# A change to a kernel

A Trainium2 kernel in raw Bass. Each change is traced through the code before it is run; then its result is given, and at the end why.

## The inputs

From the reference program:

~~~python
D_MODEL = 1024
BATCH = 1
SEQ = 512
DEPTH = 2
N_MIXERS = 2
Q_BLOCK = 128
NORM_EPS = 1e-6
FOX_HEADS = 16
FOX_HEAD_DIM = D_MODEL // FOX_HEADS
FOX_WIDTH = FOX_HEADS * FOX_HEAD_DIM
MLA_HEADS = 16
MLA_NOPE_DIM = 64
MLA_ROPE_DIM = 32
MLA_V_DIM = 64
MLA_Q_RANK = 384
MLA_KV_RANK = 256
ROPE_BASE = 10000.0
D_FF = 2816
CONV_WIDTH = 3
N_FOX_LAYERS = (DEPTH + 1) // 2
N_MLA_LAYERS = DEPTH // 2
kernel_name = 'hybrid_fox_mla_convffn_adaln'
_drawn_inputs = setup_inputs
def setup_inputs(seed: int = 0) -> dict:
    key = jax.random.key(seed)
    ks = jax.random.split(key, 20)
    D = D_MODEL
    nrm = jax.random.normal
    f32 = jnp.float32
    x = nrm(ks[0], (BATCH, SEQ, D), f32)
    c = nrm(ks[1], (BATCH, D), f32)
    ada_w = nrm(ks[2], (DEPTH, 2, D, 3 * D), f32) * D ** -0.5
    ada_b = 0.02 * nrm(ks[3], (DEPTH, 2, 3 * D), f32)
    fox_w_in = nrm(ks[4], (N_FOX_LAYERS, D, 3 * FOX_WIDTH + FOX_HEADS), f32) * D ** -0.5
    fox_w_in = fox_w_in.at[..., 3 * FOX_WIDTH:].multiply(0.1)
    fox_b_f = jnp.linspace(2.0, 6.0, FOX_HEADS, dtype=f32)[None, :] + 0.1 * nrm(ks[5], (N_FOX_LAYERS, FOX_HEADS), f32)
    fox_w_o = nrm(ks[6], (N_FOX_LAYERS, FOX_WIDTH, D), f32) * FOX_WIDTH ** -0.5
    mla_w_a = nrm(ks[7], (N_MLA_LAYERS, D, MLA_Q_RANK + MLA_KV_RANK + MLA_ROPE_DIM), f32) * D ** -0.5
    mla_g_q = 1.0 + 0.02 * nrm(ks[8], (N_MLA_LAYERS, MLA_Q_RANK), f32)
    mla_g_kv = 1.0 + 0.02 * nrm(ks[9], (N_MLA_LAYERS, MLA_KV_RANK), f32)
    mla_w_uq = nrm(ks[10], (N_MLA_LAYERS, MLA_Q_RANK, MLA_HEADS * (MLA_NOPE_DIM + MLA_ROPE_DIM)), f32) * MLA_Q_RANK ** -0.5
    mla_w_ukv = nrm(ks[11], (N_MLA_LAYERS, MLA_KV_RANK, MLA_HEADS * (MLA_NOPE_DIM + MLA_V_DIM)), f32) * MLA_KV_RANK ** -0.5
    mla_w_o = nrm(ks[12], (N_MLA_LAYERS, MLA_HEADS * MLA_V_DIM, D), f32) * (MLA_HEADS * MLA_V_DIM) ** -0.5
    ffn_w_in = nrm(ks[13], (DEPTH, D, 2 * D_FF), f32) * D ** -0.5
    ffn_conv_w = nrm(ks[14], (DEPTH, CONV_WIDTH, 2 * D_FF), f32) * CONV_WIDTH ** -0.5
    ffn_conv_b = 0.02 * nrm(ks[15], (DEPTH, 2 * D_FF), f32)
    ffn_w_out = nrm(ks[16], (DEPTH, D_FF, D), f32) * D_FF ** -0.5
    final_g = 1.0 + 0.02 * nrm(ks[17], (D,), f32)
    return {'x': x, 'c': c, 'ada_w': ada_w, 'ada_b': ada_b,
            'fox_w_in': fox_w_in, 'fox_b_f': fox_b_f, 'fox_w_o': fox_w_o,
            'mla_w_a': mla_w_a, 'mla_g_q': mla_g_q, 'mla_g_kv': mla_g_kv,
            'mla_w_uq': mla_w_uq, 'mla_w_ukv': mla_w_ukv, 'mla_w_o': mla_w_o,
            'ffn_w_in': ffn_w_in, 'ffn_conv_w': ffn_conv_w, 'ffn_conv_b': ffn_conv_b,
            'ffn_w_out': ffn_w_out, 'final_g': final_g}
def setup_inputs(seed=0):
    import zlib
    import numpy as np
    out = dict(_drawn_inputs(seed))
    spreads = {}
    factors = {'mla_g_q': 8.0, 'mla_g_kv': 8.0, 'ffn_conv_b': 3.645, 'final_g': 2.886}
    for name, (base, spread) in spreads.items():
        noise = np.random.default_rng([zlib.crc32(name.encode()), seed]).standard_normal(out[name].shape)
        drawn = base * np.exp(spread * noise) if base else spread * noise
        out[name] = jnp.asarray(drawn.astype(out[name].dtype))
    for name, factor in factors.items():
        out[name] = (out[name] * factor).astype(out[name].dtype)
    return out
~~~

## The kernel

This version passes the check below. Parts that the changes do not touch are left out, as marked.

~~~python
from contextlib import ExitStack
import numpy as np
import concourse.bass as bass
from concourse import mybir
F32 = mybir.dt.float32
F32R = mybir.dt.float32r
BF16 = mybir.dt.bfloat16
ALU = mybir.AluOpType
ACT = mybir.ActivationFunctionType
AX = mybir.AxisListType
P = 128
D = 1024
DT = D // P
S = 512
QB = S // P
HEADS = 16
HD = 64
# ... lines 18 to 20 left out
QR, KVR = 384, 256
QRT, KVRT = QR // P, KVR // P
FF = 2816
FFT = FF // P
DOWN_K = (8, 7, 7)
SUBS = 4
MODT = 3 * DT
# ... lines 28 to 31 left out
C_F = 0
# ... lines 33 to 36 left out
C_MA = C_DOWN0 + 3 * DT
# ... lines 38 to 42 left out
C_UP, C_DOWN = (C_UP0, C_UP1), (C_DOWN0, C_DOWN1)
T_F = 0
# ... lines 45 to 48 left out
T_MA = T_DOWN0 + DT
# ... lines 50 to 53 left out
T_UP, T_DOWN = (T_UP0, T_UP1), (T_DOWN0, T_DOWN1)
U_FOX, U_MLA = 0, HEADS * QB
H_FOX, H_MLA = 0, HEADS
FOX_TR = 2 * QB + 1
MLA_TR = QB + 1
R_FOX = 0
R_MLA = R_FOX + FOX_TR * PAIRS
# ... lines 61 to 65 left out
AG = 192
AGN = 3 * D // AG
AK = DT // 2
AH = 2 * AGN
V_C = 0
V_B = V_C + DT
# ... lines 72 to 74 left out
V_ROWS = V_GKV + KVRT
# ... lines 76 to 90 left out
def build(nc, x, c, ada_w, ada_b, fox_w_in, fox_b_f, fox_w_o, mla_w_a, mla_g_q, mla_g_kv,
          mla_w_uq, mla_w_ukv, mla_w_o, ffn_w_in, ffn_conv_w, ffn_conv_b, ffn_w_out, final_g,
          rope, out):
    with ExitStack() as ctx:
        def sb(name, shape, dt):
            return ctx.enter_context(nc.sbuf_tensor(name, shape, dt))
        def sem(name):
            return ctx.enter_context(nc.semaphore(name))
        xT = sb("xT", [P, DT, S], F32)
        hh = sb("hh", [P, DT, S], F32R)
        hl = sb("hl", [P, DT, S], F32R)
        gh = sb("gh", [P, FFT * S], F32R)
        gl = sb("gl", [P, FFT * S], F32R)
# ... lines 104 to 106 left out
        tmp = sb("tmp", [P, 6, S], F32)
        ssq = sb("ssq", [P, S], F32)
        ada_buf = sb("ada_buf", [P, 2, AK, AG], F32)
        ada_acc = sb("ada_acc", [P, 3 * D], F32)
        ada_part = sb("ada_part", [P, AG], F32)
        sel = sb("sel", [P, HEADS, P], BF16)
        cum = sb("cum", [P, S], BF16)
        rope_sb = sb("rope_sb", [P, S], F32)
        ident = sb("ident", [P, P], F32)
        ident_b = sb("ident_b", [P, P], BF16)
        mask_b = sb("mask_b", [P, P], BF16)
        ones = sb("ones", [P, P], F32)
        inv_n = sb("inv_n", [P, 3], F32)
        cols = sb("cols", [P, V_ROWS], F32)
        conv = sb("conv", [P, 2, 4, 2 * FFT], F32)
# ... lines 122 to 127 stand in the diff
        nmax = sb("nmax", [P, 8], F32)
        rsum = sb("rsum", [P, 8], F32)
        rinv = sb("rinv", [P, 8], F32)
        def bank(name):
            return ctx.enter_context(nc.psum_tensor(name, [P, S], F32))
        PJ = [bank(f"pj{i}") for i in range(2)]
        SC = [bank(f"sc{i}") for i in range(2)]
        TR = [bank(f"tr{i}") for i in range(2)]
        OV = [bank(f"ov{i}") for i in range(2)]
# ... lines 137 to 160 left out
        def rotate(dve, bk, a, b, out_rows, c):
            dve.tensor_tensor(a, bk[HD:MQ, :], rope_sb[HD:MQ, :], ALU.mult).then_inc(rot, 1)
            dve.tensor_tensor(b, bk[MQ:P, :], rope_sb[MQ:P, :], ALU.mult).then_inc(rot, 1)
            dve.wait_ge(rot, c * 2 + 2)
            dve.tensor_tensor(out_rows, a, b, ALU.add).then_inc(rot_ok, 1)
# ... lines 166 to 185 left out
        conv_in = [sem(f"conv_in{i}") for i in range(2)]
        rest_in = sem("rest_in")
        consts = sem("consts")
# ... lines 189 to 201 stand in the diff
        sil = sem("sil")
        sq = sem("sq")
        ssq_s = sem("ssq_s")
# ... lines 205 to 211 left out
        h_lo = sem("h_lo")
# ... lines 213 to 237 left out
        gate_s = sem("gate_s")
        g_hi = sem("g_hi")
        g_lo = sem("g_lo")
# ... lines 241 to 249 stand in the diff
        @block.sync
        def _(sp):
            vec = stage[:, 0, :]
            for src, r0, n in ((c.rearrange("b (t q) -> (b t) q", q=P), V_C, DT),
                               (ada_b.rearrange("l s (t q) -> (l s t) q", q=P), V_B, SUBS * MODT),
                               (final_g.rearrange("(t q) -> t q", q=P), V_GF, DT),
# ... lines 256 to 262 stand in the diff
                    sp.wait_ge(w_hi, n - 1)
                    sp.wait_ge(w_lo, n - 1)
            def load(n0, kt, src, c0=0, c1=P):
                sp.dma_start(raw[:, n0 % 2, 0:kt, c0:c1], src.rearrange("(t p) n -> p t n", p=P)
                             ).then_inc(raw_in[n0 % 2], 16)
            fox = fox_w_in[0]
            load(C_F, DT, fox[:, 3 * D:3 * D + HEADS], 0, HEADS)
            load(C_F, DT, fox[:, 0:P - HEADS], HEADS, P)
            load(C_FOX, DT, fox[:, 0:P])
            sp.dma_start(bf_sb[:, :], fox_b_f.rearrange("l h -> h l")).then_inc(rest_in, 16)
            sp.dma_start(rope_sb[HD:P, :], rope).then_inc(rest_in, 16)
            for l in range(2):
                if l == 1:
                    sp.wait_ge(cols_r, 2)
                for j in range(3):
                    sp.dma_start(stage[0:2 * FFT, 1 + j, :],
# ... lines 279 to 287 stand in the diff
            with sp.Fori(0, (PAIRS - 2) // 2) as i:
                for j in range(6):
                    slot_free(i * 6 + (C_FOX + 6 + j))
                    load(C_FOX + j, DT, fox[:, bass.ds(i * (2 * P) + ((2 + j // 3) * P + (j % 3) * D), P)])
            def dense(base, src):
                with sp.Fori(0, DT // 2) as i:
                    for j in range(2):
                        slot_free(i * 2 + (base + j))
                        load(base + j, DT, src[:, bass.ds(i * (2 * P) + j * P, P)])
# ... lines 297 to 318 left out
            with sp.Fori(0, HEADS) as i:
                slot_free(i * 2 + C_MLA)
                uq = mla_w_uq[0]
                load(C_MLA, QRT, uq[:, bass.ds(i * MQ, MQ)], 0, MQ)
                load(C_MLA, QRT, uq[:, bass.ds(i * MQ + (HD + ROPE // 2), ROPE // 2)], MQ, MQ + ROPE // 2)
                load(C_MLA, QRT, uq[:, bass.ds(i * MQ + HD, ROPE // 2)], MQ + ROPE // 2, P)
                slot_free(i * 2 + (C_MLA + 1))
# ... lines 326 to 336 stand in the diff
            pool.memset(ones[:, :], 1.0).then_inc(consts, 1)
            for j, n in enumerate((D, QR, KVR)):
                pool.memset(inv_n[:, j:j + 1], 1.0 / n).then_inc(consts, 1)
            pool.memset(eps[:, :], EPS).then_inc(consts, 1)
            pool.wait_ge(pc, 1)
            pool.affine_select(out=ident[:, :], in_=ident[:, :], compare_op=ALU.not_equal, fill=1.0,
                               base=0, pattern=[[-1, P]], channel_multiplier=1).then_inc(consts, 1)
            def fetch(k, g, half):
# ... lines 345 to 356 stand in the diff
            pool.affine_select(out=ident_b[:, :], in_=ident_b[:, :], compare_op=ALU.not_equal, fill=1.0,
                               base=0, pattern=[[-1, P]], channel_multiplier=1).then_inc(pc, 1)
            pool.affine_select(out=mask_b[:, :], in_=mask_b[:, :], compare_op=ALU.is_ge, fill=MASKED,
# ... lines 360 to 362 left out
                pool.affine_select(out=sel[:, :, :], in_=sel[:, :, :], compare_op=ALU.not_equal, fill=1.0,
                                   base=-32 * part, pattern=[[-1, HEADS], [0, P]], channel_multiplier=1
                                   ).then_inc(pc, 1)
# ... lines 366 to 374 stand in the diff
                    pool.tensor_tensor(buf[:, 0:2, :], buf[:, 0:2, :], buf[:, 2:4, :], ALU.add
                                       ).then_inc(ada_step, 1)
                    pool.wait_ge(ada_step, s0 + 2)
                    if half == 0:
                        pool.tensor_tensor(ada_part[:, :], buf[:, 0, :], buf[:, 1, :], ALU.add).then_inc(ada_used, 1)
                    else:
                        pool.tensor_tensor(buf[:, 0, :], buf[:, 0, :], buf[:, 1, :], ALU.add
                                           ).then_inc(ada_step, 1)
                        pool.wait_ge(ada_step, s0 + 3)
                        pool.wait_ge(ada_used, used)
                        pool.tensor_tensor(ada_acc[:, bass.ds(g * AG, AG)], ada_part[:, :], buf[:, 0, :],
                                           ALU.add).then_inc(ada_used, 1)
                    if not last:
# ... lines 388 to 393 stand in the diff
                    fetch(k, 0, half)
                with pool.Fori(0, AGN - 1) as g:
                    group(k, g, False)
                group(k, AGN - 1, True)
        @block.scalar
        def _(act):
            def split(n0, i=0, per=0):
                kt = chunk_k(n0)
                n = i * per + n0
                act.wait_ge(raw_in[n0 % 2], landed(n0, i, per))
                if per or n0 >= 2:
# ... lines 405 to 410 stand in the diff
                act.wait_ge(mod_ok, k + 1)
                for kt in range(DT):
                    act.wait_ge(pre, DT * k + kt + 1)
                    act.activation(hh[:, kt, :], hpre[kt % 2], ACT.Identity,
                                   bias=mod[:, k, kt:kt + 1]).then_inc(h_hi, 1)
            act.wait_ge(cols_t, 1)
# ... lines 417 to 427 stand in the diff
                    act.activation(xT[:, 4 * f:4 * f + 4, t * P:(t + 1) * P], SC[f][:, :], ACT.Copy
                                   ).then_inc(x_e, 1)
            act.wait_ge(x_e, 2 * QB)
            for kt in range(DT):
# ... lines 432 to 437 stand in the diff
            act.wait_ge(ev_d, T_F + 1)
            act.activation(fga[2], fga[0], ACT.Abs).then_inc(ev_a, 1)
            act.wait_ge(ev_a, T_F + 1)
            act.activation(fga[3], fga[2], ACT.Exp, scale=-1.0).then_inc(fg_a, 1)
            act.wait_ge(fg_a, 1)
            act.activation(fga[4], fga[3], ACT.Ln, bias=ones[0:HEADS, 0:1]).then_inc(fg_a, 1)
            def fox_q(n, par):
                act.wait_ge(mm, n + 1)
                act.activation(q_tile(gh, par), PJ[pbank(0, par)][:, :], ACT.Copy, scale=FOX_SCALE
                               ).then_inc(ev_a, 1)
            def fox_k(n, par):
                act.wait_ge(mm, n + 1)
                act.activation(k_tile(gh, par), PJ[pbank(1, par)][:, :], ACT.Copy).then_inc(ev_a, 1)
            def fox_v(n, par):
                act.wait_ge(mm, n + 1)
                act.activation(vT[:, 0:S // 2], PJ[pbank(2, par)][:, 0:S // 2], ACT.Copy).then_inc(ev_a, 1)
# ... lines 454 to 463 left out
            def turned(h, b, r, bk):
                act.wait_ge(tr_r, r + 1)
                act.activation(pt_view(gh, h, b), TR[bk][:, 0:(b + 1) * P].rearrange("p (k q) -> p k q", q=P),
                               ACT.Copy).then_inc(tr_hi, 1)
            def o_take(h, t, hd):
                act.wait_ge(pv, hd + 1)
                rows = slice(h * HD, (h + 1) * HD)
                act.activation(tile(gh, t)[rows, :], OV[h][rows, :], ACT.Copy).then_inc(o_hi, 1)
            def fox_step(i, s, fill, nxt):
# ... lines 473 to 481 left out
                if s < 16 and u == 2:
                    act.wait_ge(tr_r, R + (FOX_TR * j + 2))
                    act.activation(v_all(gh), TR[(FOX_TR * j + 1) % 2][:, :], ACT.Copy).then_inc(tr_hi, 1)
# ... lines 485 to 524 left out
            def mlp(l, norm_n):
                C, T = C_UP[l], T_UP[l]
                def pair(i, par, nxt):
                    m = i * 2 + par
                    for side, y in ((0, tmp[:, par, :]), (1, tmp[:, 2 + par, :])):
                        j = 2 * par + side
                        split_after(C + j, i, 4, nxt)
                        f = m + side * FFT
                        act.activation(y, PJ[(T + j) % 2][:, :], ACT.Identity, bias=ccol(l, 3, f),
                                       scale=ccol(l, 2, f)).then_inc(ev_a, 1)
                    act.wait_ge(ev_d, i * 4 + (T + 2 * par + 1))
                    act.activation(tmp[:, par, :], tmp[:, par, :], ACT.Silu).then_inc(silu_s, 1)
# ... lines 537 to 542 stand in the diff
                    pair(FFT // 2 - 1, par, 4 * (FFT // 2 - 1))
                C, T = C_DOWN[l], T_DOWN[l]
                def down(i, nxt):
                    for j in range(6):
                        if nxt is not None and C + nxt + j + 2 >= C_END:
                            act.wait_ge(mm, C + nxt + j + 1)
                        else:
                            split_after(C + j, i, 6, nxt)
# ... lines 551 to 561 left out
            for j in range(QRT + KVRT + 1):
                act.wait_ge(mm, C_MA + j + 1)
                split(C_MA + j + 2)
                if j < QRT + KVRT:
                    done = SSQ_END[N_CQ - 1] + 1 + j + (1 if j >= QRT else 0)
                    if j > 0:
                        act.wait_ge(ssq_s, done - (1 if j == QRT else 0))
                    act.activation(tmp[:, 5, :], PJ[(T_MA + j) % 2][:, :], ACT.Square).then_inc(ev_a, 1)
# ... lines 570 to 577 left out
            for j in range(QRT + KVRT):
                act.wait_ge(cn_pre, j + 1)
                act.activation(hh[:, j, :], tmp[:, j, :], ACT.Copy).then_inc(cn_hi, 1)
            def mla_nope(n_q):
                act.wait_ge(mm, n_q + 1)
                act.activation(rot1[0:HD, :], PJ[T_MLA % 2][0:HD, :], ACT.Copy).then_inc(nope, 1)
# ... lines 584 to 588 left out
            def mla_take_kv(par, n_kv):
                act.wait_ge(mm, n_kv + 1)
                act.activation(k_tile(gh, par)[0:HD, :], PJ[(T_MLA + 1) % 2][0:HD, :], ACT.Copy).then_inc(k_hi, 1)
                act.activation(vT[0:HD, :], PJ[(T_MLA + 1) % 2][HD:P, :], ACT.Copy).then_inc(ev_a, 1)
# ... lines 593 to 624 left out
            with act.Fori(1, last) as t:
# ... lines 626 to 629 left out
            dense(C_MLAO, T_MLAO, 5)
            norm(5)
# ... lines 632 to 643 stand in the diff
                return ap.bitcast(F32)
            def split(n0, i=0, per=0):
                kt = chunk_k(n0)
                dve.wait_ge(w_hi, i * per + (n0 + 1))
                dve.tensor_tensor(wl[:, n0 % 2, 0:kt, :], raw[:, n0 % 2, 0:kt, :],
                                  f32(wh[:, n0 % 2, 0:kt, :]), ALU.subtract).then_inc(w_lo, 1)
            def split_after(n0, i, per, nxt):
                if nxt is None:
                    split(n0 + 2, i, per)
                elif nxt + n0 + 2 < C_END:
# ... lines 654 to 660 stand in the diff
                                  ).then_inc(mod_ok, 1)
            def norm(n):
                dve.wait_ge(dev, n + 1)
                if n:
                    dve.wait_ge(diag_s, n)
                dve.reciprocal(stat[:, 1, :], stat[:, 0, :]).then_inc(rstd, 1)
                dve.wait_ge(rstd, n + 1)
                for b in range(QB):
                    ins = dve.tensor_scalar(diag[:, b * P:(b + 1) * P], ident[:, :], stat[:, 1, b:b + 1],
                                            None, ALU.mult)
                ins.then_inc(diag_s, 1)
            def modulated(k, norm_n):
                dve.wait_ge(mod_ok, k + 1)
                dve.wait_ge(rb, norm_n + 1)
                def low(kt):
                    dve.wait_ge(h_hi, DT * k + kt + 1)
                    dve.scalar_tensor_tensor(out=hl[:, kt, :], in0=hpre[kt % 2], scalar=mod[:, k, kt:kt + 1],
                                             in1=f32(hh[:, kt, :]), op0=ALU.add, op1=ALU.subtract
                                             ).then_inc(h_lo, 1)
                for kt in range(DT):
                    if kt >= 2:
                        dve.wait_ge(h_lo, DT * k + kt - 1)
                    dve.scalar_tensor_tensor(out=hpre[kt % 2], in0=xT[:, kt, :],
                                             scalar=mod[:, k, DT + kt:DT + kt + 1], in1=OV[1][:, :],
                                             op0=ALU.mult, op1=ALU.mult).then_inc(pre, 1)
# ... lines 686 to 718 stand in the diff
            dve.wait_ge(rest_in, 32)
            dve.tensor_scalar(fga[0], PJ[T_F % 2][0:HEADS, :], bf_sb[:, 0:1], None, ALU.add).then_inc(ev_d, 1)
            dve.wait_ge(ev_d, T_F + 1)
# ... lines 722 to 726 left out
            dve.tensor_tensor_scan(fga[0], fga[5], fga[4], 0.0, ALU.mult, ALU.add).then_inc(fg_d, 1)
# ... lines 728 to 748 left out
            def fox_v(n_tile, par):
                dve.wait_ge(ev_a, n_tile + 1)
                dve.tensor_copy(vT[:, S // 2:S], PJ[pbank(2, par)][:, S // 2:S]).then_inc(ev_d, 1)
# ... lines 752 to 759 left out
            def normalise(u, unit):
# ... lines 761 to 765 left out
                dve.tensor_scalar(prob[u % 4][:, 0:nc_], prob[u % 4][:, 0:nc_], rinv[:, c], None,
                                  ALU.mult).then_inc(pn, 1)
            def turned(h, b, r, bk):
                dve.wait_ge(tr_hi, r + 1)
                dve.tensor_tensor(pt_view(gl, h, b), TR[bk][:, 0:(b + 1) * P].rearrange("p (k q) -> p k q", q=P),
                                  f32(pt_view(gh, h, b)), ALU.subtract).then_inc(tr_lo, 1)
# ... lines 772 to 815 left out
            def residual(m, j, tile_n, bk, k, norm_n):
                g = mod[:, k, 2 * DT + m:2 * DT + m + 1] if isinstance(m, int) else \
                    mod[:, k, bass.ds(m + 2 * DT, 1)]
                dve.scalar_tensor_tensor(out=xtile(m), in0=PJ[bk][:, :], scalar=g, in1=xtile(m),
                                         op0=ALU.mult, op1=ALU.add).then_inc(ev_d, 1)
                dve.wait_ge(ev_a, tile_n + 1)
                dve.wait_ge(ssq_s, m + (SSQ_END[norm_n - 1] + 1))
                dve.tensor_tensor(ssq[:, :], ssq[:, :], sqb[j % 2], ALU.add).then_inc(ssq_s, 1)
            def dense(C, T, k, norm_n):
                def step(i, j, nxt):
                    split_after(C + j, i, 2, nxt)
                    dve.wait_ge(mm, i * 2 + (C + j + 1))
# ... lines 828 to 834 left out
            def mlp(l, k, norm_n):
                C, T = C_UP[l], T_UP[l]
                def pair(i, par, nxt):
                    m = i * 2 + par
                    yg, yv = tmp[:, par, :], tmp[:, 2 + par, :]
                    for side, y in ((0, yg), (1, yv)):
# ... lines 841 to 844 left out
                        dve.wait_ge(ev_a, i * 4 + (T + j + 1))
                        dve.scalar_tensor_tensor(out=y[:, 1:S], in0=bk[:, 0:S - 1], scalar=ccol(l, 1, f),
                                                 in1=y[:, 1:S], op0=ALU.mult, op1=ALU.add).then_inc(tap, 1)
                        dve.wait_ge(tap, i * 4 + (2 * FFT * l + j + 1))
                        dve.scalar_tensor_tensor(out=y[:, 2:S], in0=bk[:, 0:S - 2], scalar=ccol(l, 0, f),
                                                 in1=y[:, 2:S], op0=ALU.mult, op1=ALU.add).then_inc(ev_d, 1)
                    dve.wait_ge(silu_s, m + (FFT * l + 1))
                    dve.wait_ge(ev_d, i * 4 + (T + 2 * par + 2))
                    dve.tensor_tensor(yv, yg, yv, ALU.mult).then_inc(gate_s, 1)
                    dve.wait_ge(g_hi, m + (FFT * l + 1))
                    dve.tensor_tensor(tile(gl, m), yv, f32(tile(gh, m)), ALU.subtract).then_inc(g_lo, 1)
# ... lines 856 to 860 left out
                C, T = C_DOWN[l], T_DOWN[l]
                def down(i, nxt):
                    for j in range(6):
                        split_after(C + j, i, 6, nxt)
                        if j % 3 == 2:
                            dve.wait_ge(mm, i * 6 + (C + j + 1))
                            residual(i * 2 + j // 3, j // 3, i * 2 + (T + j // 3), (T + j // 3) % 2, k, norm_n)
                dve.memset(ssq[:, :], 0.0).then_inc(ssq_s, 1)
# ... lines 869 to 881 stand in the diff
            for j in range(QRT + KVRT + 1):
                bk = PJ[(T_MA + j) % 2]
                split(C_MA + j + 2)
                dve.wait_ge(ev_a, T_MA + j + 1) if j < QRT + KVRT else dve.wait_ge(mm, C_MA + j + 1)
                if j < QRT + KVRT:
                    dve.tensor_copy(tmp[:, j, :], bk[:, :]).then_inc(ev_d, 1)
                    extra = 1
                    if j == QRT:
# ... lines 890 to 894 left out
                    dve.tensor_tensor(ssq[:, :], ssq[:, :], tmp[:, 5, :], ALU.add).then_inc(ssq_s, 1)
                    if j == QRT:
                        norm(N_CQ)
                else:
# ... lines 899 to 901 left out
                    dve.tensor_tensor(k_tile(gl, 0)[HD:MQ, :], tmp[HD:MQ, 5, :],
                                      f32(k_tile(gh, 0)[HD:MQ, :]), ALU.subtract).then_inc(kr_lo, 1)
                    dve.wait_ge(ev_a, T_MA + j + 1)
                    dve.tensor_tensor(k_tile(gl, 1)[HD:MQ, :], tmp[HD:MQ, 5, :],
                                      f32(k_tile(gh, 1)[HD:MQ, :]), ALU.subtract).then_inc(ev_d, 1)
            def latent(j, n, gcol):
                dve.wait_ge(rb, n + 1)
                dve.scalar_tensor_tensor(out=tmp[:, j, :], in0=tmp[:, j, :], scalar=cols[:, gcol:gcol + 1],
                                         in1=OV[1][:, :], op0=ALU.mult, op1=ALU.mult).then_inc(cn_pre, 1)
            dve.wait_ge(ev_d, T_MA + QRT + KVRT)
# ... lines 912 to 916 left out
            for j in range(QRT + KVRT):
                dve.wait_ge(cn_hi, j + 1)
                dve.tensor_tensor(hl[:, j, :], tmp[:, j, :], f32(hh[:, j, :]), ALU.subtract).then_inc(cn_lo, 1)
# ... lines 920 to 927 left out
            def mla_take_kv(h, par, tile_kv):
                dve.wait_ge(ev_a, tile_kv + 1)
                dve.wait_ge(k_hi, h + 1)
                dve.tensor_tensor(k_tile(gl, par)[0:HD, :], PJ[(T_MLA + 1) % 2][0:HD, :],
                                  f32(k_tile(gh, par)[0:HD, :]), ALU.subtract).then_inc(ev_d, 1)
# ... lines 933 to 937 left out
            def mla_step(t, s, fill, nxt):
# ... lines 939 to 946 left out
                if s < 8 and b == 3:
                    dve.wait_ge(tr_hi, R + (MLA_TR * j + 2))
                    dve.tensor_tensor(v_half(gl, j), tr_half((R_MLA + MLA_TR * j + 1) % 2),
                                      f32(v_half(gh, j)), ALU.subtract).then_inc(tr_lo, 1)
# ... lines 951 to 967 left out
            with dve.Fori(1, last) as t:
                for s in range(8):
# ... lines 970 to 977 stand in the diff
            norm(6)
            dve.wait_ge(rb, N_FINAL + 1)
            for kt in range(DT):
                dve.scalar_tensor_tensor(out=xT[:, kt, :], in0=xT[:, kt, :],
                                         scalar=cols[:, V_GF + kt:V_GF + kt + 1], in1=OV[1][:, :],
                                         op0=ALU.mult, op1=ALU.mult).then_inc(fin, 1)
        @block.tensor
        def _(pe):
            def product(n0, i, per, j0, j1, rh, rl, bank_, start=True, stop=True):
                s = n0 % 2
                kts = chunk_k(n0)
                if j0 == 0:
                    pe.wait_ge(w_hi, i * per + (n0 + 1))
                    pe.wait_ge(w_lo, i * per + (n0 + 1))
                for j in range(j0, min(j1, 3 * kts)):
                    kt, term = divmod(j, 3)
                    ins = pe.matmul(bank_[:, :], (wl if term == 2 else wh)[:, s, kt, :],
                                    (rl if term == 1 else rh)(kt),
                                    start=start and j == 0, stop=stop and j == 3 * kts - 1)
                    if j == 3 * kts - 1:
                        ins.then_inc(mm, 1)
            def bank_free(tile_n):
                if not isinstance(tile_n, int) or tile_n >= 2:
                    pe.wait_ge(ev_a, tile_n - 1)
                    pe.wait_ge(ev_d, tile_n - 1)
            def h_h(kt):
# ... lines 1004 to 1009 stand in the diff
                    ins = pe.matmul(OV[0][:, b:b + 1], ssq[:, b * P:(b + 1) * P], inv_n[:, col:col + 1],
                                    start=True, stop=True)
                ins.then_inc(mean, 1)
            def spread(n):
# ... lines 1014 to 1052 stand in the diff
            pe.wait_ge(pc, 10)
            def scores(u, unit, rows, par, b, head=None):
                nc_ = (b + 1) * P
                sc = SC[u % 2][:, 0:nc_]
                pe_wait_used(unit)
                q = slice(b * P, (b + 1) * P)
                for term in range(3):
                    pe.matmul(sc, q_tile(gl if term == 2 else gh, par)[rows, q],
# ... lines 1061 to 1069 left out
            def turn(u, unit, r, bk):
# ... lines 1071 to 1073 left out
                for kb in range(b + 1):
                    ins = pe.transpose(TR[bk][:, kb * P:(kb + 1) * P] if u // QB % 2 == 0 else
                                       TR[bk][:, (b - kb) * P:(b - kb + 1) * P],
                                       prob[u % 4][:, kb * P:(kb + 1) * P], ident[:, :])
                ins.then_inc(tr_r, 1)
# ... lines 1079 to 1081 left out
            def weighted(h, r_last):
                pe.wait_ge(tr_lo, r_last + 1)
                for kb in range(QB):
                    o = pt_off(h, kb, kb)
                    n = S - kb * P
                    for term in range(3):
                        ins = pe.matmul(OV[h][:, kb * P:S], v_all(gl if term == 2 else gh)[:, kb * P:(kb + 1) * P],
                                        (gl if term == 1 else gh)[:, o:o + n],
                                        start=kb == 0 and term == 0, stop=kb == QB - 1 and term == 2)
                ins.then_inc(pv, 1)
            def fox_step(i, s, fill):
# ... lines 1093 to 1116 left out
                if s < 16 and u == 2:
                    pe.wait_ge(ev_d, t0)
                    for q in range(QB):
                        ins = pe.transpose(TR[(FOX_TR * j + 1) % 2][:, q * P:(q + 1) * P],
                                           vT[:, q * P:(q + 1) * P], ident[:, :])
                    ins.then_inc(tr_r, 1)
# ... lines 1123 to 1130 left out
            def dense(C, T, heads_done):
                def step(i, j):
                    bank_free(i * 2 + (T + j))
                    product(C + j, i, 2, 0, 3 * DT, lambda kt: tile(gh, kt), lambda kt: tile(gl, kt),
                            PJ[(T + j) % 2])
                pe.wait_ge(o_lo, heads_done)
                with pe.Fori(0, DT // 2) as i:
# ... lines 1138 to 1148 stand in the diff
                        if j % 3 == 0:
                            bank_free(i * 2 + (T_DOWN[l] + j // 3))
                        pe.wait_ge(g_lo, FFT * l + k0 + DOWN_K[j % 3])
# ... lines 1152 to 1173 stand in the diff
            pe.wait_ge(dev, N_CQ + 1)
            norm(N_CKV, 2)
            spread(N_CKV)
            def uq_h(kt):
                return hh[:, kt, :]
            def uq_l(kt):
                return hl[:, kt, :]
# ... lines 1181 to 1184 left out
            pe.wait_ge(cn_lo, QRT + KVRT)
# ... lines 1186 to 1189 left out
            def mla_step(t, s, fill):
# ... lines 1191 to 1213 left out
                if s < 8 and b == 2:
                    for q in range(QB):
                        ins = pe.transpose(TR[(R_MLA + MLA_TR * j + 1) % 2][:, q * HD:(q + 1) * HD],
                                           vT[0:HD, q * P:(q + 1) * P], ident[0:HD, 0:HD])
                    ins.then_inc(tr_r, 1)
            for s in range(8):
                mla_step(0, s, True)
            last = HEADS // 2 - 1
            with pe.Fori(1, last) as t:
                for s in range(8):
# ... lines 1224 to 1244 stand in the diff
        'mla_w_uq', 'mla_w_ukv', 'mla_w_o', 'ffn_w_in', 'ffn_conv_w', 'ffn_conv_b', 'ffn_w_out', 'final_g']
def rope_table():
    freq = np.float32(10000.0) ** (-np.arange(0, ROPE, 2, dtype=np.float32) / np.float32(ROPE))
    ang = (np.arange(S, dtype=np.float32)[:, None] * freq[None, :].astype(np.float32)).T.astype(np.float64)
# ... lines 1249 to 1264 left out
~~~

## The check

Each version is built for the chip and then run in the instruction-level simulator with its race detector on. The run must end, and the outputs must be finite and agree with the reference within bounds. A version can fail by a data race, a semaphore race, a deadlock, NaN or inf, wrong values, a read of memory that it has not written, or a refusal by the build. The simulator fills memory that was never written with NaN and refuses most reads of bytes that still belong to an earlier tile.

## Change 1, to the kernel above

~~~diff
--- before.py
+++ after.py
@@ -122,6 +122,7 @@
         mod = sb("mod", [P, SUBS, MODT], F32)
         csil = sb("csil", [P, DT], F32)
         eps = sb("eps", [P, 1], F32)
+        early = sb("early", [P, 8], F32)
         bf_sb = sb("bf_sb", [HEADS, 1], F32)
         diag = sb("diag", [P, S], F32)
         stat = sb("stat", [P, 2, QB], F32)
@@ -189,13 +190,15 @@
         pc = sem("pc")
         cols_t = sem("cols_t")
         cols_r = sem("cols_r")
-        x_in = [sem(f"x_in{i}") for i in range(2)]
+        x_in = [sem(f"x_in{i}") for i in range(QB)]
         x_t = sem("x_t")
         x_e = sem("x_e")
         ada_in = [sem(f"ada_in{i}") for i in range(2)]
         ada_used = sem("ada_used")
         ada_step = sem("ada_step")
-        ada_dve = sem("ada_dve")
+        ada0_in = [sem(f"ada0_in{i}") for i in range(6)]
+        gate_cols = sem("gate_cols")
+        gate_ok = sem("gate_ok")
         ada_cols = sem("ada_cols")
         mod_pre = sem("mod_pre")
         mod_ok = sem("mod_ok")
@@ -241,9 +244,14 @@
         fin = sem("fin")
         fin_t = sem("fin_t")
         fin_e = sem("fin_e")
-        out_s = [sem(f"out_s{i}") for i in range(2)]
-        xs = [tmp[:, 2 * i:2 * i + 2, :].rearrange("p a s -> p (a s)") for i in range(2)]
+        out_s = sem("out_s")
+        xs = [tmp[:, 2 * i:2 * i + 2, :].rearrange("p a s -> p (a s)") for i in range(2)] + \
+             [ada_acc[:, i * D:(i + 1) * D] for i in range(2)]
         stage = tmp[:, 4:6, :].rearrange("p a (j q) -> p (a j) q", q=P)
+        first_ada = [g[:, 0:DT * S].rearrange("p (t n) -> p t n", n=S) if i < 2 else
+                     g[:, DT * S:2 * DT * S].rearrange("p (t n) -> p t n", n=S) if i < 4 else g[:, :, :]
+                     for i, g in enumerate((gh, gl, gh, gl, hh, hl))]
+        first_ada = first_ada[4:] + first_ada[:4]
         block = ctx.enter_context(nc.Block())
         def landed(n0, i, per):
             return slot_count(n0) if not per else i * (slot_count(n0 + per) - slot_count(n0)) + slot_count(n0)
@@ -256,7 +264,7 @@
                                (mla_g_q.rearrange("l (t q) -> (l t) q", q=P), V_GQ, QRT),
                                (mla_g_kv.rearrange("l (t q) -> (l t) q", q=P), V_GKV, KVRT)):
                 sp.dma_start(vec[r0:r0 + n, :], src).then_inc(vec_in, 16)
-            for t in range(2):
+            for t in range(QB):
                 sp.dma_start(xs[t], x[0, t * P:(t + 1) * P, :]).then_inc(x_in[t], 16)
             def slot_free(n):
                 if not isinstance(n, int) or n >= 2:
@@ -279,9 +287,6 @@
                                  ffn_conv_w[l, j].rearrange("(t q) -> t q", q=P)).then_inc(conv_in[l], 16)
                 sp.dma_start(stage[0:2 * FFT, 4, :],
                              ffn_conv_b[l].rearrange("(t q) -> t q", q=P)).then_inc(conv_in[l], 16)
-            for t in range(2, QB):
-                sp.wait_ge(x_t, 2 * (t - 1))
-                sp.dma_start(xs[t % 2], x[0, t * P:(t + 1) * P, :]).then_inc(x_in[t % 2], 16)
             for j in range(1, 6):
                 slot_free(C_FOX + j)
                 load(C_FOX + j, DT, fox[:, (j % 3) * D + (j // 3) * P:(j % 3) * D + (j // 3 + 1) * P])
@@ -326,11 +331,12 @@
                 load(C_MLA + 1, KVRT, mla_w_ukv[0][:, bass.ds(i * P, P)])
             dense(C_MLAO, mla_w_o[0])
             mlp(1)
-            for t in range(QB):
-                sp.wait_ge(fin_e, 2 * (t + 1))
-                sp.dma_start(out[0, t * P:(t + 1) * P, :], xs[t % 2]).then_inc(out_s[t % 2], 16)
-            for s in out_s:
-                sp.wait_ge(s, 16 * QB // 2)
+            for f in range(2):
+                for t in range(QB):
+                    sp.wait_ge(fin_e, QB * f + t + 1)
+                    sp.dma_start(out[0, t * P:(t + 1) * P, f * S:(f + 1) * S], xs[t][:, f * S:(f + 1) * S]
+                                 ).then_inc(out_s, 16)
+            sp.wait_ge(out_s, 16 * 2 * QB)
         @block.gpsimd
         def _(pool):
             pool.memset(ident[:, :], 0.0).then_inc(pc, 1)
@@ -345,12 +351,9 @@
                 w = ada_w[k // 2, k % 2][half * AK * P:(half + 1) * AK * P, :]
                 src = w[:, bass.ds(g * AG, AG)].rearrange("(t p) n -> p t n", p=P)
                 pool.dma_start(ada_buf[:, half, :, :], src).then_inc(ada_in[half], 16)
-            for half in range(2):
-                fetch(0, 0, half)
-            with pool.Fori(1, AGN) as g:
-                for half in range(2):
-                    pool.wait_ge(ada_used, g * 2 + (half - 1))
-                    fetch(0, g, half)
+            for i in range(6):
+                pool.dma_start(first_ada[i], ada_w[0, 0][:, i * S:(i + 1) * S]
+                               .rearrange("(t p) n -> p t n", p=P).bitcast(F32R)).then_inc(ada0_in[i], 16)
             for t in (ident_b[:, :], mask_b[:, :], sel[:, :, :], cum[:, :]):
                 pool.memset(t, 0.0).then_inc(pc, 1)
             pool.wait_ge(pc, 5)
@@ -366,9 +369,9 @@
             def group(k, g, last):
                 for half in range(2):
                     buf = ada_buf[:, half, :, :]
-                    used = g * 2 + (AH * k + half)
+                    used = g * 2 + (AH * (k - 1) + half)
                     s0 = g * 5 + (5 * AGN * (k - 1) + 2 * half)
-                    pool.wait_ge(ada_in[half], g * 16 + 16 * (AGN * k + 1))
+                    pool.wait_ge(ada_in[half], g * 16 + 16 * (AGN * (k - 1) + 1))
                     coef = csil[:, half * AK:(half + 1) * AK].rearrange("p (t o) -> p t o", o=1)
                     pool.tensor_tensor(buf, buf, coef.to_broadcast([P, AK, AG]), ALU.mult).then_inc(ada_step, 1)
                     pool.wait_ge(ada_step, s0 + 1)
@@ -388,6 +391,7 @@
                         pool.wait_ge(ada_used, used + 1)
                         fetch(k, g + 1, half)
             pool.wait_ge(sil, 1)
+            pool.wait_ge(x_t, 2 * QB)
             for k in range(1, SUBS):
                 pool.wait_ge(ada_cols, k)
                 for half in range(2):
@@ -405,6 +409,7 @@
                     act.wait_ge(mm, n - 1)
                 act.activation(wh[:, n0 % 2, 0:kt, :], raw[:, n0 % 2, 0:kt, :], ACT.Copy).then_inc(w_hi, 1)
             def norm(n):
+                act.activation(early[:, n:n + 1], eps[:, 0:1], ACT.Sqrt)
                 act.wait_ge(mean, n + 1)
                 act.activation(stat[:, 0, :], OV[0][:, 0:QB], ACT.Sqrt, bias=eps[:, 0:1]).then_inc(dev, 1)
             def modulated(k):
@@ -417,11 +422,6 @@
             act.activation(cols[:, :], TR[0][:, 0:V_ROWS], ACT.Copy).then_inc(cols_r, 1)
             act.wait_ge(cols_r, 1)
             act.activation(csil[:, :], cols[:, V_C:V_C + DT], ACT.Silu).then_inc(sil, 1)
-            split(0)
-            split(1)
-            for l in range(2):
-                act.wait_ge(cols_t, l + 2)
-                act.activation(conv[:, l, :, :], TR[(l + 1) % 2][:, 0:8 * FFT], ACT.Copy).then_inc(cols_r, 1)
             for t in range(QB):
                 for f in range(2):
                     act.wait_ge(x_t, 2 * t + f + 1)
@@ -432,6 +432,10 @@
                 if kt >= 2:
                     act.wait_ge(ssq_s, kt)
                 act.activation(sqb[kt % 2], xT[:, kt, :], ACT.Square).then_inc(sq, 1)
+            for l in range(2):
+                act.wait_ge(cols_t, l + 2)
+                act.activation(conv[:, l, :, :], TR[1][:, 0:8 * FFT], ACT.Copy).then_inc(cols_r, 1)
+                split(l)
             norm(0)
             modulated(0)
             split(2)
@@ -537,6 +541,7 @@
                     act.wait_ge(gate_s, m + (FFT * l + 1))
                     act.activation(tile(gh, m), tmp[:, 2 + par, :], ACT.Copy).then_inc(g_hi, 1)
                 with act.Fori(0, FFT // 2 - 1) as i:
+                    act.activation(early[:, 7:8], eps[:, 0:1], ACT.Silu)
                     for par in range(2):
                         pair(i, par, None)
                 for par in range(2):
@@ -632,12 +637,10 @@
             modulated(3)
             mlp(1, 6)
             norm(6)
-            for t in range(QB):
-                for f in range(2):
-                    act.wait_ge(fin_t, 2 * t + f + 1)
-                    if t >= 2:
-                        act.wait_ge(out_s[t % 2], 16 * (t // 2))
-                    act.activation(xs[t % 2][:, f * S:(f + 1) * S], SC[f][:, :], ACT.Copy).then_inc(fin_e, 1)
+            for f in range(2):
+                for t in range(QB):
+                    act.wait_ge(fin_t, QB * f + t + 1)
+                    act.activation(xs[t][:, f * S:(f + 1) * S], SC[t % 2][:, :], ACT.Copy).then_inc(fin_e, 1)
         @block.vector
         def _(dve):
             def f32(ap):
@@ -654,7 +657,7 @@
                     split(nxt + n0 + 2)
             def modulation(k):
                 dve.wait_ge(ada_cols, k + 1)
-                dve.tensor_tensor(mod[:, k, :], OV[1][:, 0:MODT],
+                dve.tensor_tensor(mod[:, k, :], SC[0][:, 0:MODT],
                                   cols[:, V_B + MODT * k:V_B + MODT * (k + 1)], ALU.add).then_inc(mod_pre, 1)
                 dve.wait_ge(mod_pre, k + 1)
                 dve.tensor_scalar(mod[:, k, DT:2 * DT], mod[:, k, DT:2 * DT], 1.0, None, ALU.add
@@ -686,33 +689,24 @@
                     if kt:
                         low(kt - 1)
                 low(DT - 1)
-            dve.wait_ge(sil, 1)
-            with dve.Fori(0, AGN) as g:
-                acc = ada_acc[:, bass.ds(g * AG, AG)]
-                for half in range(2):
-                    dve.wait_ge(ada_in[half], g * 16 + 16)
-                    for t in range(AK):
-                        kt = half * AK + t
-                        w = ada_buf[:, half, t, :]
-                        if kt == 0:
-                            dve.tensor_scalar(acc, w, csil[:, 0:1], None, ALU.mult).then_inc(ada_dve, 1)
-                            continue
-                        dve.wait_ge(ada_dve, g * (DT - 2) + (kt - (1 if kt > AK - 1 else 0)))
-                        if kt == AK:
-                            dve.wait_ge(ada_used, g * 2 + 1)
-                        ins = dve.scalar_tensor_tensor(out=acc, in0=w, scalar=csil[:, kt:kt + 1], in1=acc,
-                                                       op0=ALU.mult, op1=ALU.add)
-                        ins.then_inc(ada_used if t == AK - 1 else ada_dve, 1)
             dve.memset(ssq[:, :], 0.0).then_inc(ssq_s, 1)
             for kt in range(DT):
                 dve.wait_ge(sq, kt + 1)
                 dve.wait_ge(ssq_s, kt + 1)
                 dve.tensor_tensor(ssq[:, :], ssq[:, :], sqb[kt % 2], ALU.add).then_inc(ssq_s, 1)
+            norm(0)
             split(0)
             split(1)
-            modulation(0)
-            norm(0)
+            dve.wait_ge(ada_cols, 1)
+            dve.tensor_tensor(mod[:, 0, 0:2 * DT], TR[0][:, 0:2 * DT], cols[:, V_B:V_B + 2 * DT], ALU.add
+                              ).then_inc(mod_pre, 1)
+            dve.wait_ge(mod_pre, 1)
+            dve.tensor_scalar(mod[:, 0, DT:2 * DT], mod[:, 0, DT:2 * DT], 1.0, None, ALU.add
+                              ).then_inc(mod_ok, 1)
             modulated(0, 0)
+            dve.wait_ge(gate_cols, 1)
+            dve.tensor_tensor(mod[:, 0, 2 * DT:MODT], SC[0][:, 2 * DT:MODT], cols[:, V_B + 2 * DT:V_B + MODT],
+                              ALU.add).then_inc(gate_ok, 1)
             split(2)
             dve.memset(fga[5], 1.0).then_inc(fg_d, 1)
             dve.wait_ge(mm, C_F + 1)
@@ -869,13 +863,14 @@
                 with dve.Fori(0, DT // 2 - 1) as i:
                     down(i, None)
                 down(DT // 2 - 1, 6 * (DT // 2 - 1))
+            modulation(1)
+            dve.wait_ge(gate_ok, 1)
             dense(C_FOXO, T_FOXO, 0, 1)
-            modulation(1)
             norm(1)
             modulated(1, 1)
             mlp(0, 1, 2)
+            norm(2)
             modulation(2)
-            norm(2)
             modulated(2, 2)
             s0 = SSQ_END[N_CQ - 1]
             dve.memset(ssq[:, :], 0.0).then_inc(ssq_s, 1)
@@ -970,8 +965,8 @@
                     mla_step(t, s, True, None)
             for s in range(12):
                 mla_step(last, s, s < QB, 4 * last)
+            modulation(3)
             dense(C_MLAO, T_MLAO, 2, 5)
-            modulation(3)
             norm(5)
             modulated(3, 5)
             mlp(1, 3, 6)
@@ -1004,6 +999,13 @@
                 return hh[:, kt, :]
             def h_l(kt):
                 return hl[:, kt, :]
+            def two_tiles(C, T, h0):
+                for kt in range(DT):
+                    pe.wait_ge(h_lo, h0 + kt + 1)
+                    for j in range(2):
+                        if kt == 0:
+                            bank_free(T + j)
+                        product(C + j, 0, 0, 3 * kt, 3 * kt + 3, h_h, h_l, PJ[(T + j) % 2])
             def norm(n, col):
                 pe.wait_ge(ssq_s, SSQ_END[n])
                 for b in range(QB):
@@ -1014,39 +1016,50 @@
                 pe.wait_ge(diag_s, n + 1)
                 pe.matmul(OV[1][:, :], ones[:, :], diag[:, :], start=True, stop=True).then_inc(rb, 1)
             def modulation(k):
-                pe.wait_ge(ada_used, AH * (k + 1))
+                pe.wait_ge(ada_used, AH * k)
                 for t in range(MODT):
-                    ins = pe.matmul(OV[1][:, t:t + 1], ada_acc[:, t * P:(t + 1) * P], ones[:, 0:1],
+                    ins = pe.matmul(SC[0][:, t:t + 1], ada_acc[:, t * P:(t + 1) * P], ones[:, 0:1],
                                     start=True, stop=True)
                 ins.then_inc(ada_cols, 1)
             pe.wait_ge(consts, 6)
             pe.wait_ge(vec_in, 16 * 5)
             pe.transpose(TR[0][:, 0:V_ROWS], stage[0:V_ROWS, 0, :], ident[0:V_ROWS, 0:V_ROWS]).then_inc(cols_t, 1)
-            for l in range(2):
-                pe.wait_ge(conv_in[l], 16 * 4)
-                if l == 1:
-                    pe.wait_ge(cols_r, 1)
-                for j in range(4):
-                    ins = pe.transpose(TR[(l + 1) % 2][:, j * 2 * FFT:(j + 1) * 2 * FFT],
-                                       stage[0:2 * FFT, 1 + j, :], ident[0:2 * FFT, 0:2 * FFT])
-                ins.then_inc(cols_t, 1)
             for t in range(QB):
-                pe.wait_ge(x_in[t % 2], 16 * (t // 2 + 1))
+                pe.wait_ge(x_in[t], 16)
                 for f in range(2):
                     if t:
                         pe.wait_ge(x_e, 2 * t + f - 1)
                     for q in range(4):
                         kt = 4 * f + q
-                        ins = pe.transpose(SC[f][:, q * P:(q + 1) * P], xs[t % 2][:, kt * P:(kt + 1) * P],
+                        ins = pe.transpose(SC[f][:, q * P:(q + 1) * P], xs[t][:, kt * P:(kt + 1) * P],
                                            ident[:, :])
                     ins.then_inc(x_t, 1)
-            modulation(0)
+            def first_modulation(i):
+                pe.wait_ge(ada0_in[i], 16)
+                for q in range(4):
+                    for kt in range(DT):
+                        ins = pe.matmul((TR if i < 4 else SC)[0][:, 4 * i + q:4 * i + q + 1],
+                                        first_ada[i][:, kt, q * P:(q + 1) * P].bitcast(F32), csil[:, kt:kt + 1],
+                                        start=kt == 0, stop=kt == DT - 1)
+                return ins
+            pe.wait_ge(sil, 1)
+            for l in range(2):
+                first_modulation(l)
+                pe.wait_ge(conv_in[l], 16 * 4)
+                if l == 1:
+                    pe.wait_ge(cols_r, 2)
+                for j in range(4):
+                    ins = pe.transpose(TR[1][:, j * 2 * FFT:(j + 1) * 2 * FFT],
+                                       stage[0:2 * FFT, 1 + j, :], ident[0:2 * FFT, 0:2 * FFT])
+                ins.then_inc(cols_t, 1)
             norm(0, 0)
+            first_modulation(2)
             spread(0)
-            for kt in range(DT):
-                pe.wait_ge(h_lo, kt + 1)
-                product(C_F, 0, 0, 3 * kt, 3 * kt + 3, h_h, h_l, PJ[T_F % 2])
-            for j in range(3):
+            first_modulation(3).then_inc(ada_cols, 1)
+            first_modulation(4)
+            first_modulation(5).then_inc(gate_cols, 1)
+            two_tiles(C_F, T_F, 0)
+            for j in range(1, 3):
                 bank_free(T_FOX + j)
                 product(C_FOX + j, 0, 0, 0, 3 * DT, h_h, h_l, PJ[(T_FOX + j) % 2])
             pe.wait_ge(cum_ok, 2)
@@ -1138,11 +1151,14 @@
                     for j in range(2):
                         step(i, j)
             def mlp(l):
-                pe.wait_ge(h_lo, DT * (2 * l + 2))
-                with pe.Fori(0, FFT // 2) as i:
-                    for j in range(4):
+                def up(i, js):
+                    for j in js:
                         bank_free(i * 4 + (T_UP[l] + j))
                         product(C_UP[l] + j, i, 4, 0, 3 * DT, h_h, h_l, PJ[(T_UP[l] + j) % 2])
+                two_tiles(C_UP[l], T_UP[l], DT * (2 * l + 1))
+                up(0, (2, 3))
+                with pe.Fori(1, FFT // 2) as i:
+                    up(i, range(4))
                 with pe.Fori(0, DT // 2) as i:
                     for j in range(6):
                         k0 = sum(DOWN_K[:j % 3])
@@ -1152,22 +1168,18 @@
                         product(C_DOWN[l] + j, i, 6, 0, 3 * DOWN_K[j % 3], lambda kt: tile(gh, k0 + kt),
                                 lambda kt: tile(gl, k0 + kt), PJ[(T_DOWN[l] + j // 3) % 2],
                                 start=j % 3 == 0, stop=j % 3 == 2)
+            modulation(1)
             dense(C_FOXO, T_FOXO, HEADS)
-            modulation(1)
             norm(1, 0)
             spread(1)
             mlp(0)
+            norm(2, 0)
             modulation(2)
-            norm(2, 0)
             spread(2)
-            for j in range(QRT + KVRT + 1):
+            two_tiles(C_MA, T_MA, DT * 2)
+            for j in range(2, QRT + KVRT + 1):
                 bank_free(T_MA + j)
-                if j == 0:
-                    for kt in range(DT):
-                        pe.wait_ge(h_lo, DT * 2 + kt + 1)
-                        product(C_MA, 0, 0, 3 * kt, 3 * kt + 3, h_h, h_l, PJ[T_MA % 2])
-                else:
-                    product(C_MA + j, 0, 0, 0, 3 * DT, h_h, h_l, PJ[(T_MA + j) % 2])
+                product(C_MA + j, 0, 0, 0, 3 * DT, h_h, h_l, PJ[(T_MA + j) % 2])
                 if j == QRT:
                     norm(N_CQ, 1)
             spread(N_CQ)
@@ -1224,21 +1236,20 @@
                     mla_step(t, s, True)
             for s in range(12):
                 mla_step(last, s, s < QB)
+            modulation(3)
             dense(C_MLAO, T_MLAO, 2 * HEADS)
-            modulation(3)
             norm(5, 0)
             spread(5)
             mlp(1)
             norm(6, 0)
             spread(6)
-            pe.wait_ge(fin, DT)
-            for t in range(QB):
-                for f in range(2):
-                    if t:
-                        pe.wait_ge(fin_e, 2 * t + f - 1)
+            for f in range(2):
+                pe.wait_ge(fin, 4 * (f + 1))
+                for t in range(QB):
+                    if 4 * f + t >= 2:
+                        pe.wait_ge(fin_e, 4 * f + t - 1)
                     for q in range(4):
-                        kt = 4 * f + q
-                        ins = pe.transpose(SC[f][:, q * P:(q + 1) * P], xT[:, kt, t * P:(t + 1) * P],
+                        ins = pe.transpose(SC[t % 2][:, q * P:(q + 1) * P], xT[:, 4 * f + q, t * P:(t + 1) * P],
                                            ident[:, :])
                     ins.then_inc(fin_t, 1)
 _INS = ['x', 'c', 'ada_w', 'ada_b', 'fox_w_in', 'fox_b_f', 'fox_w_o', 'mla_w_a', 'mla_g_q', 'mla_g_kv',
~~~

### Trace

1. Hunks in order.
- `early` [P,8] is new.
- `x_in` grows to 4 semaphores; `ada_dve` goes; `ada0_in` (6), `gate_cols` and `gate_ok` arrive.
- `out_s` becomes one semaphore; `xs[2]`, `xs[3]` lie in `ada_acc[:, 0:2D]`; `first_ada` views hh, hl, gh, gl.
- SP loads all x tiles at once; the output goes out in halves.
- Pool loads six 512-column blocks and waits `x_t` 8 once before the k loop; `group` counts from k-1.
- ACT: `early` activations; conv copies and `split(0/1)` move after the squares; new output order.
- DVE: SC[0] replaces OV[1] in `modulation`; the first modulation loop is removed; modulations 1 and 3 move ahead of dense.
- PE: `two_tiles`, `first_modulation`, conv transposes later and both in TR[1], output order f then t.

2. `first_ada` order. The list is gh lower, gl lower, gh upper, gl upper, hh, hl, then rotated to hh, hl, gh lower, gl lower, gh upper, gl upper. The upper view ends at 2*8*512 = 8192 of 22*512 = 11264, so it is in bounds. Block i covers columns 512i..512i+511; column `4*i + q` is feature tile 4i+q, so 0..15 are shift and scale and 16..23 gate. Rows `(t p) n -> p t n` match `csil[:, kt]`. The arithmetic is right.

3. Are the operands legal? The matmul takes an F32 bitcast stationary [128,128] and F32 moving [128,1]. The DMA destination is F32R. The Trainium skill's DMA page says that a float32r destination always casts and that a cast needs SWDGE; `pool.dma_start` is SWDGE, so the queue is legal. Whether that cast rounds the weights is not stated. If it does, only the first modulation shifts, by a small relative amount. This stays a minor value risk.

4. Are hh and hl overwritten too early? ACT writes hh after `mod_ok` 1, DVE's reaction to `ada_cols` 1, which is on the last matmul of `first_modulation(3)`. Matmuls complete in program order, so blocks 0 to 3 are consumed. The gate blocks in the upper halves of gh and gl are read before `two_tiles`, and q/k writes wait on `mm`, which comes later in PE order. hpre's place is left out.

5. TR[0]: `cols` is copied from it by ACT. PE waits `sil` 1, issued after `act.wait_ge(cols_r, 1)`, before writing there. DVE reads columns 0..15 after `ada_cols` 1; PE next reaches TR after h_lo waits that DVE meets later. Each column runs its eight accumulations to the end before the next `start`, so clearing the bank's bits loses no open sum.

6. SC[0] for the gate: ACT's last x copy from it must be done. PE passes `norm(0, 0)`, which waits ssq_s from squares that ACT issued after `act.wait_ge(x_e, 2 * QB)`. Ordered. DVE reads after `gate_cols` 1; scores come after `cum_ok`, produced later on DVE. `gate_ok` guards the read of `mod[:, 0, 16:24]` in dense.

7. Conv and the start-up order. conv0: PE waits conv_in[0] 64, transposes to TR[1], cols_t 2; ACT copies, cols_r 2; SP then loads conv1; PE waits `cols_r` 2 before reusing TR[1], cols_t 3. ACT between them does `split(0)`, which needs only raw and no `mm`. DVE runs the sums, then `norm(0)` waiting dev 1, from ACT after both conv copies. PE's `norm(0,0)` follows the conv transposes. No cycle appears.

8. Stage overlap question. `stage` is tmp 4:6, and the squares into `sqb` now precede the conv copies on ACT. If sqb were in tmp 4:6, ACT's squares would be unordered with PE's reads of `stage`. The definition of sqb is in the left-out lines; nothing printed places it. `tmp[:, 5, :]` is a square buffer in MLA, but sqb is named separately. Left open as the main hidden risk.

9. x path: four separate semaphores, each waited at 16. SC[f] reuse waits `x_e` 2t+f-1: t=1,f=0 gives 1, t=3,f=1 gives 6; each is the previous copy of that bank. `xs[2]`, `xs[3]` share ada_acc; Pool's first write there follows `pool.wait_ge(x_t, 2 * QB)`, and PE has then made all eight groups.

10. Pool counts, AGN 16, AH 32. k=1, g=0: ada_in needs 16, `used` 0 and 1; g=7: 128, 14 and 15; g=15: 256, 30 and 31. k=2, g=0: 16*17 = 272. k=3 ends at ada_used 96, which PE's `AH * k` expects. The removed DVE share no longer enters any count. ada_cols runs 1 (first), 2, 3, 4, as `k + 1` and `pool.wait_ge(ada_cols, k)` need.

11. `modulation(1)` and `(3)` write SC[0] before dense. PE has by then turned every probability tile and weighted it after tr_lo, and a tile's normalising follows the score reads. The first lines of `turn` are left out, but weighted's `tr_lo` wait follows DVE after those tiles. For k=2, DVE reads SC[0] before `modulated(2, 2)`, and PE waits h_lo before MLA scores. DVE and PE keep matching order: norm(2), then modulation(2), then spread.

12. `two_tiles`. C_F: chunks 0 and 1 need w_hi, w_lo 1 and 2, both split before; PJ[0] and PJ[1] are separate banks, so two open groups do not clear each other. The `mm` increments come at kt=7, chunk 0 then 1. The next loop starts at j=1, so C_FOX is not repeated (this takes C_FOX as C_F+1, matching the loads). mlp: h0 is 8 for l=0 and 24 for l=1, the k of `modulated`. Then j=2,3, i=1..10: 44 chunks. C_MA: h0 16, j=2..5. Both opening chunks are split by the preceding phase's `nxt` prefetch, so no wait needs PE's own later `mm`.

13. `early`: eps is written by Pool; at ACT's first `norm`, cols_t 1 has been waited for, and PE gave it after `consts` 6, which includes eps. Columns 0..6 are per norm, 7 is the Silu dummy; nothing reads them, and ACT is FIFO. The rewrites of column 7 are separated by waits that depend on later ACT results.

14. Output: PE's n=4f+t waits fin_e n-1: n=2 needs 1, n=7 needs 6, each the previous copy of SC[t%2]. `fin` 4 or 8 covers kt 0..3 or 4..7. ACT's fin_t and SP's `QB * f + t + 1` use the same order. out_s is waited only at its full 128, so shared DMA counts do no harm. ada_acc was last read in modulation 3.

15. Space: printed tensors plus 24 KiB for the unseen raw, wh, wl come to about 210,600 bytes against about 212,800 usable; the growth is 32 bytes. The unseen part keeps this an estimate.

16. Weighing. No printed line gives a fault. The riskiest new access is the load of ada blocks into hh and hl, closed by `first_modulation(3).then_inc(ada_cols, 1)` ahead of `mod_ok`. Remaining risks are the unseen place of sqb against `stage`, which would be a race, and rounding in the F32R load. The forecast is a pass, with moderate confidence.

Verdict before the run: it passes the check (chance of passing: 62 in 100).

### Result

The version passed the check.

## Why change 1 passed

A near version failed with a data race:

~~~text
PsumBankConflict: PSUM bank conflict (core 0): DVE READ(tr0) and the earlier PE WRITE(tr0) both use PSUM bank 4, partitions 0-31, and nothing orders them: the earlier instruction is PE instruction #183 and engine DVE is only synchronized with PE instructions through #174.
Prior Instruction I-4701 :  PE Matmult out=[dt.float32@tr0_set+17:[[512, 128], [1, 1]]] in=[dt.float32@csil_set:[[8, 128], [1, 1]], dt.float32@gh_set+4224:[[11264, 128], [1, 128]]] start_tensor_calc=True stop_tensor_calc=False tile_size=(128, 128) tile_position=(0, 0) 
[cut]
~~~

From that version to this one:

~~~diff
--- before.py
+++ after.py
@@ -706,5 +706,5 @@
             modulated(0, 0)
             dve.wait_ge(gate_cols, 1)
-            dve.tensor_tensor(mod[:, 0, 2 * DT:MODT], TR[0][:, 2 * DT:MODT], cols[:, V_B + 2 * DT:V_B + MODT],
+            dve.tensor_tensor(mod[:, 0, 2 * DT:MODT], SC[0][:, 2 * DT:MODT], cols[:, V_B + 2 * DT:V_B + MODT],
                               ALU.add).then_inc(gate_ok, 1)
             split(2)
@@ -1039,5 +1039,5 @@
                 for q in range(4):
                     for kt in range(DT):
-                        ins = pe.matmul(TR[0][:, 4 * i + q:4 * i + q + 1],
+                        ins = pe.matmul((TR if i < 4 else SC)[0][:, 4 * i + q:4 * i + q + 1],
                                         first_ada[i][:, kt, q * P:(q + 1) * P].bitcast(F32), csil[:, kt:kt + 1],
                                         start=kt == 0, stop=kt == DT - 1)
~~~

The weak point is DVE's read `TR[0][:, 0:2 * DT]`. It waits only for `ada_cols` 1, which PE gives on the last matmul of `first_modulation(3)`. PE then goes straight on to `first_modulation(4)` with no wait for that read. The code keeps the two apart with `(TR if i < 4 else SC)[0]`: blocks 4 and 5 write another bank, and DVE reads the gate from `SC[0]` after `gate_cols` 1.

In the near version all six blocks wrote `TR[0]`. The message names PE's write at `tr0_set+17` from `gh_set+4224`, which is `first_ada[4]` with q = 1. DVE was synchronised only through PE instruction #174, and the write is #183. The DVE instruction is cut off; it is likely the 16-column read, since the gate read waits for the last of these matmuls. Columns 0 to 15 and 17 are disjoint, but the Trainium skill's PSUM page says two engines collide on a bank and quadrant, not on an address; the message applies the same rule.

`SC[0]` is free by then: PE's `pe.wait_ge(cols_r, 2)` is met by an ACT copy issued after `act.wait_ge(x_e, 2 * QB)`, so every x copy is done.

On a chip. No chip run of this version is shown, and a pass in the simulator leaves that open.

The trace in hindsight. Steps 5 and 6 decided it: step 5 places PE's next use of TR after the `h_lo` waits, and step 6 orders `SC[0]`. Neither says that the bank split is what keeps the early `TR[0]` read apart from the gate matmuls, and step 16 named the hh and hl loads as riskiest instead. The run settles the doubt of step 3 about F32R values and that of step 8 about `sqb` against `stage`, for the simulator only. Steps 6 (`SSQ_END`), 8 (`sqb`), 11 (`turn`), 12 (the opening splits) and 15 (24 KiB unseen) rested on left-out lines or an estimate.

To carry over. When a PSUM result is published in two parts by two semaphores, check that the matmuls issued after the first increment write a different bank or quadrant from the one the other engine is then reading, or first wait for that read; disjoint columns of one bank are not enough.
